# A change to a kernel

A Trainium2 kernel in Tile for eight cores. Each change is traced through the code before it is run; then its result is given, and at the end why.

## The inputs

From the reference program:

~~~python
D_MODEL = 2048
BATCH = 1
SEQ = 512
DEPTH = 1
N_META = 16
CHUNK = 64
META_PAD = CHUNK - N_META
MLSTM_HEADS = 8
QK_HEAD_DIM = D_MODEL // 16
V_HEAD_DIM = D_MODEL // 8
D_QK = MLSTM_HEADS * QK_HEAD_DIM
D_V = MLSTM_HEADS * V_HEAD_DIM
D_CONV = D_MODEL
CONV_WIDTH = 31
PEER_HEADS = 8
PEER_KEYS = 128
PEER_EXPERTS = PEER_KEYS * PEER_KEYS
PEER_TOPK = 16
PEER_QDIM = 256
PEER_HALF = PEER_QDIM // 2
PEER_BLOCK = 128
FORGET_BIAS = 3.0
LOG_ZERO_GATE = -1.0e4
EPS = 1e-6
SEG_SIZES = (D_QK, D_QK, D_V, D_V, MLSTM_HEADS, MLSTM_HEADS, MLSTM_HEADS, MLSTM_HEADS, 2 * D_CONV, 2 * D_MODEL)
SPLIT_POINTS = tuple(sum(SEG_SIZES[:i + 1]) for i in range(len(SEG_SIZES) - 1))
D_IN_TOTAL = sum(SEG_SIZES)
kernel_name = 'hybrid_mlstm_conformer_peer_encoder'
_drawn_inputs = setup_float32
def setup_float32(seed: int = 0) -> dict:
    key = jax.random.key(0)
    ks = jax.random.split(key, 20)
    def nrm(kk, shape, scale):
        return jax.random.normal(kk, shape, jnp.float32) * scale
    f_f0 = SPLIT_POINTS[4]
    f_b0 = SPLIT_POINTS[6]
    b_in = nrm(ks[4], (DEPTH, D_IN_TOTAL), 0.02)
    b_in = b_in.at[:, f_f0:f_f0 + MLSTM_HEADS].add(FORGET_BIAS).at[:, f_b0:f_b0 + MLSTM_HEADS].add(FORGET_BIAS)
    return {
        'x': nrm(ks[0], (BATCH, SEQ, D_MODEL), 1.0),
        'meta_tokens': nrm(ks[1], (N_META, D_MODEL), 1.0),
        'norm1_w': 1.0 + nrm(ks[2], (DEPTH, D_MODEL), 0.02),
        'w_in': nrm(ks[3], (DEPTH, D_MODEL, D_IN_TOTAL), D_MODEL ** -0.5),
        'b_in': b_in,
        'mlstm_norm_w': 1.0 + nrm(ks[5], (DEPTH, D_V), 0.02),
        'w_mlstm_out': nrm(ks[6], (DEPTH, D_V, D_MODEL), D_V ** -0.5),
        'conv_w': nrm(ks[7], (DEPTH, CONV_WIDTH, D_CONV), CONV_WIDTH ** -0.5),
        'conv_b': nrm(ks[8], (DEPTH, D_CONV), 0.02),
        'conv_ln_w': 1.0 + nrm(ks[9], (DEPTH, D_CONV), 0.02),
        'conv_ln_b': nrm(ks[10], (DEPTH, D_CONV), 0.02),
        'w_conv_out': nrm(ks[11], (DEPTH, D_CONV, D_MODEL), D_CONV ** -0.5),
        'b_conv_out': nrm(ks[12], (DEPTH, D_MODEL), 0.02),
        'w_o': nrm(ks[13], (DEPTH, D_MODEL, D_MODEL), D_MODEL ** -0.5),
        'norm2_w': 1.0 + nrm(ks[14], (DEPTH, D_MODEL), 0.02),
        'peer_w_q': nrm(ks[15], (DEPTH, D_MODEL, PEER_HEADS * PEER_QDIM), D_MODEL ** -0.5),
        'peer_sub_keys': nrm(ks[16], (DEPTH, 2, PEER_KEYS, PEER_HALF), PEER_HALF ** -0.5),
        'peer_u': nrm(ks[17], (DEPTH, PEER_EXPERTS, D_MODEL), D_MODEL ** -0.5),
        'peer_v': nrm(ks[18], (DEPTH, PEER_EXPERTS, D_MODEL), 0.5),
        'final_norm_w': 1.0 + nrm(ks[19], (D_MODEL,), 0.02),
    }
def setup_float32(seed=0):
    import zlib
    import numpy as np
    out = dict(_drawn_inputs(seed))
    spreads = {}
    factors = {}
    for name, (base, spread) in spreads.items():
        noise = np.random.default_rng([zlib.crc32(name.encode()), seed]).standard_normal(out[name].shape)
        drawn = base * np.exp(spread * noise) if base else spread * noise
        out[name] = jnp.asarray(drawn.astype(out[name].dtype))
    for name, factor in factors.items():
        out[name] = (out[name] * factor).astype(out[name].dtype)
    return out
def setup_inputs():
    return {k: jnp.asarray(v).astype(jnp.bfloat16) for k, v in setup_float32(0).items()}
~~~

## The kernel

This version passes the check below. Parts that the changes do not touch are left out, as marked.

~~~python
import concourse.bass as bass
from concourse import mybir
from concourse.kernels.custom_comms.mesh import tile_mesh_allgather_device, tile_mesh_alltoall_device
BF = mybir.dt.bfloat16
F32 = mybir.dt.float32
U16 = mybir.dt.uint16
A = mybir.AluOpType
AF = mybir.ActivationFunctionType
AX = mybir.AxisListType
ALL = ("core_a", "core_b", "hbm")
RG = [list(range(8))]
EPS = 1e-6
NM = 16
T = 512
TT = NM + T
D = 2048
KT = 16
OFF_Q, OFF_K, OFF_V, OFF_O, OFF_G4, OFF_A, OFF_GL, OFF_GA, OFF_GB = 0, 1024, 2048, 4096, 6144, 6176, 8224, 10272, 12320
def input_shard_spec():
    col = (None, None, ALL)
    vec = (None, ALL)
    return {
        "mlstm_norm_w": vec, "w_mlstm_out": col, "conv_w": col, "conv_b": vec, "conv_ln_w": vec,
        "conv_ln_b": vec, "w_conv_out": col, "b_conv_out": vec, "w_o": col, "norm2_w": vec,
        "x": (None, ALL, None), "peer_w_q": col, "peer_u": (None, ALL, None), "peer_v": (None, ALL, None),
    }
def kernel(tc, ins, outs):
    nc = tc.nc
    out = outs[0]
    pe, act, dve, pool, sp = nc.tensor, nc.scalar, nc.vector, nc.gpsimd, nc.sync
    pidS = sp.partition_id()
    pidV = dve.partition_id()
    P0 = tc.alloc_tile_pool(name="p0", bufs=1) if False else None
    import contextlib
    import itertools
    es = contextlib.ExitStack()
    P0 = es.enter_context(tc.sbuf_pool(name="p0", bufs=1))
    PS = es.enter_context(tc.psum_pool(name="ps", bufs=8))
    def bank(shape=(128, 512), dt=F32, name="bk"):
        return PS.tile(list(shape), dt, name=name, tag="bk")
    def sub(pool_, shape, dt, name, tag=None, bufs=None):
        kw = {}
        if tag:
            kw["tag"] = tag
        if bufs:
            kw["bufs"] = bufs
        return pool_.tile(list(shape), dt, name=name, **kw)
    ident = P0.tile([128, 128], BF, name="ident")
    identf = P0.tile([128, 128], F32, name="identf")
    onesb = P0.tile([128, 128], BF, name="onesb")
    onesf = P0.tile([128, 128], F32, name="onesf")
    selF = P0.tile([2, 128], F32, name="selF")
    selB = P0.tile([2, 128], F32, name="selB")
    epsc = P0.tile([128, 1], F32, name="epsc")
    mhalf = P0.tile([128, 1], F32, name="mhalf")
    cols = P0.tile([128, 26], F32, name="cols")
    cw = P0.tile([128, 2, 31], F32, name="cw")
    fwbc = P0.tile([128, 512], BF, name="fwbc")
    KTt = P0.tile([128, 2, 128], BF, name="KTt")
    ssum = P0.tile([128, 32], BF, name="ssum")
    qsel = P0.tile([128, 128], F32, name="qsel")
    sel24 = P0.tile([24, 128], BF, name="sel24")
    iotab = P0.tile([128, 128], BF, name="iotab")
    bif = P0.tile([2, 2], F32, name="bif")
    uv = [None] * 4
    ET = mybir.EngineType
    es_m = contextlib.ExitStack()
    es_m.enter_context(tc.manual_schedule(engines={ET.PE, ET.Activation, ET.DVE, ET.Pool, ET.SP}))
    bon2 = qsel
    bon3 = P0.tile([128, 128], F32, name="bon3")
    PW = es.enter_context(tc.sbuf_pool(name="puv", bufs=1, side="right"))
    def agbuf(name):
        return PA.tile([128, 8, 512], BF, name=name, tag="ag", bufs=3)
    def uvbuf(name, shape):
        return PW.tile(shape, BF, name=name, tag="uv", bufs=4)
    es1 = contextlib.ExitStack()
    P1 = es1.enter_context(tc.sbuf_pool(name="p1", bufs=1))
    xoR = P1.tile([128, 8, 2, 64], BF, name="xoR")
    xw = P1.tile([128, 2, 512], F32, name="xw")
    uTh = [P1.tile([128, 8, 2, 4, 64], BF, name=f"uT{g}") for g in range(2)]
    uM = P1.tile([128, KT, NM], BF, name="uM")
    gr = P1.tile([2, 8, 2, 64], F32, name="gr")
    def wbuf(name):
        return P1.tile([128, KT, 256], BF, name=name, tag="w", bufs=3)
    def proj(wt, c0, n=128, meta=False, gs=range(2), pm0=None):
        pm = pm0 or bank((128, 512))
        for g in (gs if len(gs) < 2 else (1, 0)):
            for k in range(8):
                kk = 8 * (k // 4) + 4 * g + k % 4
                pe.matmul(pm[0:n, :].rearrange("p (r t) -> p r t", t=64), lhsT=wt[:, kk, c0:c0 + n], rhs=uTh[g][:, :, k // 4, k % 4, :], start=(k == 0 and (g == 0 if len(gs) < 2 else g == 1)), stop=(k == 7 and (g == 1 if len(gs) < 2 else g == 0)), skip_group_check=True)
        return pm, (proj_meta(wt, c0, n) if meta else None)
    def proj_meta(wt, c0, n=128):
        pq = bank((128, NM))
        for k in range(KT):
            pe.matmul(pq[0:n, :], lhsT=wt[:, k, c0:c0 + n], rhs=uM[:, k, :], start=(k == 0), stop=(k == KT - 1))
        return pq
    w_in = ins["w_in"][0]
    def wslice(base, n):
        return w_in[:, bass.ds(pidS * n + base, n)].rearrange("(k p) n -> p k n", p=128)
    cq, ck, co, ca, cg, cga, cgb, ccb, clw, clb, cbo, cnw, cw2, cbv = 0, 1, 2, 4, 6, 8, 10, 12, 14, 16, 18, 20, 22, 24
    def col(c):
        return cols[:, c:c + 1]
    x = ins["x"][0]
    esE = contextlib.ExitStack()
    PE_ = esE.enter_context(tc.sbuf_pool(name="pe_", bufs=1, side="right", reuse_waits="tile"))
    with tc.sbuf_pool(name="px", bufs=1) as PX:
        bones = PX.tile([128, 128], F32, name="bones")
        xt = PX.tile([128, 1024], BF, name="xt")
        warm = PX.tile([128, 1], F32, name="warm")
        w1bc = PX.tile([128, 1024], BF, name="w1bc")
        mt = PX.tile([128, 256], BF, name="mt")
        wg32 = PX.tile([128, KT, 32], BF, name="wg32")
        rows = P1.tile([26, 128], BF, name="rows")
        big = P1.tile([2, 2], BF, name="big")
        cwr = P1.tile([31, 256], BF, name="cwr")
        skr = P1.tile([128, 2, 128], BF, name="skr")
        wgl = wbuf("wgl")
        wg = P1.tile([128, KT, 34], BF, name="wg")
        ssq = PX.tile([128, 6], F32, name="ssq")
        rst = PX.tile([128, 5], F32, name="rst")
        junk = PX.tile([128, 1024], BF, name="junk")
        xs = PX.tile([128, 1024], BF, name="xs")
        xm = PX.tile([128, 256], F32, name="xm")
        ux = PX.tile([128, KT, 64], BF, name="ux")
        uss = [PX.tile([128, 2, 4, 64], BF, name=f"us{g}") for g in range(2)]
        rowsN = PX.tile([16, 128], BF, name="rowsN")
        colsN = PX.tile([128, 16], F32, name="colsN")
        wgP = PX.tile([128, KT, 48], BF, name="wgP")
        gsb = PX.tile([16, 2, 64], F32, name="gsb")
        b_in = ins["b_in"]
        bb = b_in[0, OFF_A:OFF_A + 8192].rearrange("(s c) -> s c", c=2048)[:, bass.ds(pidS * 256, 256)]
        bg = b_in[0, OFF_G4:OFF_G4 + 32].rearrange("(d g h) -> d g h", d=2, g=2)
        for e in range(2):
            sp.dma_start(out=xt[64 * e:64 * e + 64, :], in_=x[:, 1024 * e:1024 * e + 1024])
        for e in range(2):
            sp.dma_start(out=w1bc[64 * e:64 * e + 64, :], in_=ins["norm1_w"][0:1, 1024 * e:1024 * e + 1024].broadcast_to([64, 1024]))
        sp.dma_start(out=wgl[:], in_=wslice(OFF_GL, 256))
        for s_ in range(4):
            sp.dma_start(out=rows[4 + 2 * s_:6 + 2 * s_, :], in_=bb[s_].rearrange("(a p) -> a p", p=128))
        sp.dma_start(out=rows[0:2, :], in_=b_in[0, OFF_Q:OFF_Q + 2048].rearrange("(s c) -> s c", c=1024)[:, bass.ds(pidS * 128, 128)])
        sp.dma_start(out=rows[2:4, :], in_=b_in[0, bass.ds(pidS * 256 + OFF_O, 256)].rearrange("(a p) -> a p", p=128))
        sp.dma_start(out=rows[24:26, :], in_=b_in[0, bass.ds(pidS * 256 + OFF_V, 256)].rearrange("(a p) -> a p", p=128))
        for g in range(2):
            sp.dma_start(out=big[:, g:g + 1], in_=bg[:, g, bass.ds(pidS, 1)])
        vecs = ("conv_b", "conv_ln_w", "conv_ln_b", "b_conv_out", "mlstm_norm_w", "norm2_w")
        for q_, nm in enumerate(vecs[3:]):
            sp.dma_start(out=rows[18 + 2 * q_:20 + 2 * q_, :], in_=ins[nm][0, :].rearrange("(a p) -> a p", p=128))
        sp.dma_start(out=cwr[:], in_=ins["conv_w"][0])
        sp.dma_start(out=skr[:], in_=ins["peer_sub_keys"][0].rearrange("h k d -> k h d"))
        dve.memset(mhalf[:], -0.5)
        dve.memset(onesf[:], 1.0)
        dve.memset(onesb[:], 1.0)
        dve.memset(epsc[:], EPS)
        dve.memset(wg[:], 0.0)
        dve.memset(wgP[:], 0.0)
        pool.affine_select(out=identf[:], in_=onesf[:], pattern=[[-1, 128]], base=0, channel_multiplier=1, compare_op=A.is_equal, fill=0.0)
        pool.affine_select(out=bon2[:], in_=onesf[:], pattern=[[-1, 128]], base=64, channel_multiplier=1, compare_op=A.is_equal, fill=0.0)
        pool.affine_select(out=bon3[:], in_=onesf[:], pattern=[[-1, 128]], base=-64, channel_multiplier=1, compare_op=A.is_equal, fill=0.0)
        pool.dma_start(out=mt[:], in_=ins["meta_tokens"][:, :].rearrange("t (e c) -> (t e) c", c=256))
        pool.dma_start(out=wg32[:], in_=w_in[:, OFF_G4:OFF_G4 + 32].rearrange("(k p) n -> p k n", p=128))
        dve.tensor_copy(out=ident[:], in_=identf[:])
        dve.tensor_tensor(out=bon2[:], in0=bon2[:], in1=bon3[:], op=A.add)
        dve.tensor_tensor(out=bon2[:], in0=bon2[:], in1=identf[:], op=A.add)
        pool.affine_select(out=bones[:].rearrange("p (t e) -> p t e", e=8), in_=onesf[:].rearrange("p (t e) -> p t e", e=8), pattern=[[-8, 16], [0, 8]], base=0, channel_multiplier=1, compare_op=A.is_ge, fill=0.0)
        pool.affine_select(out=bones[:].rearrange("p (t e) -> p t e", e=8), in_=bones[:].rearrange("p (t e) -> p t e", e=8), pattern=[[8, 16], [0, 8]], base=7, channel_multiplier=-1, compare_op=A.is_ge, fill=0.0)
        act.activation(out=warm[:], in_=mhalf[:], func=AF.Square)
        act.activation(out=junk[:], in_=xt[:], func=AF.Square, accum_out=ssq[:, 0:1])
        act.activation(out=junk[:, 0:256], in_=mt[:], func=AF.Square, accum_out=ssq[:, 4:5])
        act.dma_start(out=rowsN[:], in_=ins["norm1_w"][0, :].rearrange("(a p) -> a p", p=128))
        for q_, nm in enumerate(vecs[:3]):
            act.dma_start(out=rows[12 + 2 * q_:14 + 2 * q_, :], in_=ins[nm][0, :].rearrange("(a p) -> a p", p=128))
        for c_, bo in ((0, bon2), (4, bones)):
            mp = bank((128, 2))
            pe.matmul(mp[:, 0:1], lhsT=bo[:], rhs=ssq[:, c_:c_ + 1], start=True, stop=True)
            dve.tensor_scalar(out=ssq[:, c_ + 1:c_ + 2], in0=mp[:, 0:1], scalar1=1.0 / D, scalar2=EPS, op0=A.mult, op1=A.add)
            pool.tensor_tensor(out=rst[:, c_:c_ + 1], in0=ssq[:, c_ + 1:c_ + 2], in1=mhalf[:], op=A.pow)
        for g in range(2):
            h = slice(512 * g, 512 * g + 512)
            dve.scalar_tensor_tensor(out=xs[:, h], in0=xt[:, h], scalar=rst[:, 0:1], in1=w1bc[:, h], op0=A.mult, op1=A.mult)
        wgv = wg32[:].rearrange("p k (d g h) -> p k d g h", d=2, g=2)
        for g in range(2):
            pool.tensor_copy(out=wgP[:, :, 32 * g:32 * g + 16].rearrange("p k (h d) -> p k d h", d=2), in_=wgv[:, :, :, g, :])
        for g in range(2):
            pt = bank((128, 4, 128), BF)
            for kk in range(4):
                k = 4 * g + kk
                pe.transpose(out=pt[:, kk, :], in_=xs[:, 128 * k:128 * k + 128], identity=ident[:])
            for e in range(2):
                (act.copy if e == 0 else dve.tensor_copy)(out=uss[g][:, e], in_=pt[:, :, 64 * e:64 * e + 64])
        gps = bank((48, 64))
        for kk in range(KT):
            pe.matmul(gps[:], lhsT=wgP[:, kk, :], rhs=uss[kk // 4 % 2][:, kk // 8, kk % 4, :], start=(kk == 0), stop=(kk == KT - 1))
        for g in range(2):
            act.copy(out=gsb[:, g, :], in_=gps[32 * g:32 * g + 16, :])
        with tc.collective(replica_groups=RG, shared_outs=[uTh[0][:], uTh[1][:], gr[:]], sems=3) as cc_:
            inc = {}
            inc[0] = cc_.remote_dma_broadcast_einops(uTh[0][:], uss[0][:], remote_sem=cc_.sems[0], repeat="R p e k t -> S p R e k t")
            inc[2] = cc_.remote_dma_broadcast_einops(gr[:], gsb[:], remote_sem=cc_.sems[2], rearrange="R (S d) g t -> S d R g t")
            inc[1] = cc_.remote_dma_broadcast_einops(uTh[1][:], uss[1][:], remote_sem=cc_.sems[1], repeat="R p e k t -> S p R e k t")
            for g, dst in ((0, uTh[0]), (2, gr), (1, uTh[1])):
                cc_.wait_inc(cc_.sems[g], inc[g], acquire=[dst[:]])
        dve.tensor_scalar(out=xm[:], in0=mt[:], scalar1=rst[:, 4:5], scalar2=None, op0=A.mult)
        dve.tensor_copy(out=wg[:, :, 0:2], in_=wgv[:, :, :, 0, bass.ds(pidV, 1)].rearrange("p k d o -> p k (d o)"))
        dve.tensor_copy(out=wg[:, :, 32:34], in_=wgv[:, :, :, 1, bass.ds(pidV, 1)].rearrange("p k d o -> p k (d o)"))
        for g in range(2):
            pt = bank((128, 4, 128), BF)
            for kk in range(4):
                k = 4 * g + kk
                pe.transpose(out=pt[:, kk, :], in_=xt[:, 128 * k:128 * k + 128], identity=ident[:])
            (act.copy if g == 0 else dve.tensor_copy)(
                out=ux[:].rearrange("p (e k) t -> p e k t", e=2)[:, :, 4 * g:4 * g + 4, :],
                in_=pt[:].rearrange("p k (e t) -> p e k t", e=2),
            )
        ptm = bank((128, 2, 128))
        for h in range(2):
            pe.transpose(out=ptm[:, h, :], in_=xm[:, 128 * h:128 * h + 128], identity=identf[:])
        pt = bank((128, 16), BF)
        pe.transpose(out=pt[:], in_=rowsN[:], identity=ident[0:16, 0:16])
        dve.tensor_copy(out=colsN[:], in_=pt[:])
        dve.tensor_tensor(
            out=uM[:].rearrange("p (e h) t -> p e h t", h=2),
            in0=ptm[:].rearrange("p h (t e) -> p e h t", e=8),
            in1=colsN[:].rearrange("p (e h) -> p e h", h=2).unsqueeze(3).broadcast_to([128, 8, 2, NM]),
            op=A.mult,
        )
        act.activation(out=warm[:], in_=mhalf[:], func=AF.Softplus)
        pq = proj_meta(wg, 0, 34)
        pw = bank()
        for _ in range(5):
            pe.matmul(pw[:].rearrange("p (a b) -> p a b", a=4), lhsT=onesb[:], rhs=onesb[:].unsqueeze(1).broadcast_to([128, 4, 128]), start=True, stop=True)
        wa = wbuf("wa")
        wqk = wbuf("wqk")
        for w_ in (wa, wqk):
            pool.tensor_copy(out=w_[0:1, 0, 0:256], in_=uss[1][0:1, 0, :, :].rearrange("p a b -> p (a b)"))
        sp.dma_start(out=wa[:], in_=wslice(OFF_A, 256))
        sp.dma_start(out=wqk[:, :, 0:128], in_=wslice(OFF_Q, 128))
        sp.dma_start(out=wqk[:, :, 128:256], in_=wslice(OFF_K, 128))
        tile_mesh_alltoall_device(tc, xoR[:], ux[:], "R p (S a) t -> S p R a t", replica_groups=RG)
        dve.tensor_scalar(out=selF[:], in0=onesf[0:2, :], scalar1=-1.0, scalar2=None, op0=A.mult)
        pool.affine_select(out=selB[:], in_=selF[:], pattern=[[0, 128]], base=-1, channel_multiplier=1, compare_op=A.is_equal, fill=0.0)
        pool.affine_select(out=selF[:], in_=selF[:], pattern=[[0, 128]], base=0, channel_multiplier=1, compare_op=A.is_equal, fill=0.0)
        dve.tensor_copy(out=bif[:], in_=big[:])
        dve.tensor_scalar(out=bif[:, 1:2], in0=bif[:, 1:2], scalar1=-1.0, scalar2=None, op0=A.mult)
        def row(name):
            return PE_.tile([2, TT], F32, name=name, tag="row", bufs=6)
        Ir = row("Ir")
        nl = row("nl")
        act.activation(out=nl[:, 0:NM], in_=pq[32:34, :], func=AF.Softplus, scale=-1.0, bias=bif[:, 1:2])
        act.activation(out=nl[:, NM:TT].rearrange("p (r t) -> p r t", t=64), in_=gr[:, :, 1, :], func=AF.Softplus, scale=-1.0, bias=bif[:, 1:2])
        act.activation(out=Ir[:, 0:NM], in_=pq[0:2, :], func=AF.Identity, bias=bif[:, 0:1])
        act.activation(out=Ir[:, NM:TT].rearrange("p (r t) -> p r t", t=64), in_=gr[:, :, 0, :], func=AF.Identity, bias=bif[:, 0:1])
        RA = PE_.tile([128, TT], F32, name="RA")
        dve.memset(RA[:], 0.0)
        def scans(rev):
            d0 = 32 if rev else 0
            def v(t):
                return t[:, ::-1] if rev else t[:]
            Fc = row("Fc")
            dve.tensor_tensor_scan(out=v(Fc), data0=onesf[0:2, 0:1].broadcast_to([2, TT]), data1=v(nl), initial=0.0, op0=A.mult, op1=A.subtract)
            ar = RA[d0:d0 + 2, :]
            dve.tensor_tensor(out=ar, in0=Ir[:], in1=Fc[:], op=A.subtract)
            Mr = row("Mr")
            av = ar[:, ::-1] if rev else ar
            dve.tensor_tensor_scan(out=v(Mr), data0=av, data1=av, initial=0.0, op0=A.max, op1=A.max)
            dve.tensor_tensor(out=RA[64 + d0:66 + d0, :], in0=Fc[:], in1=Mr[:], op=A.add)
            return Mr
        sc_f = scans(False)
        lpm = [proj(wgl, 128 * a, 128, gs=[0])[0] for a in range(2)]
        pt = bank((128, 26), BF)
        pe.transpose(out=pt[:], in_=rows[:], identity=ident[0:26, 0:26])
        dve.tensor_copy(out=cols[:], in_=pt[:])
        pt = bank((128, 2, 32), BF)
        for a in range(2):
            pe.transpose(out=pt[:, a, 0:31], in_=cwr[:, 128 * a:128 * a + 128], identity=ident[0:31, 0:31])
        dve.tensor_copy(out=cw[:], in_=pt[:, :, 0:31])
    PM = es1.enter_context(tc.sbuf_pool(name="pm", bufs=1, reuse_waits="tile"))
    def f2k(name):
        return PM.tile([128, 512], F32, name=name, tag="f2k", bufs=6)
    def b1k(name, bufs=5):
        return PM.tile([128, 512], BF, name=name, tag="b1k", bufs=bufs)
    def load_u(j):
        uv[j] = uvbuf(f"ut{j}", [128, KT, 512])
        sp.dma_start_transpose(out=uv[j][:], in_=ins["peer_u"][0, 512 * j:512 * j + 512, :])
    load_u(0)
    wv = wbuf("wv")
    sp.dma_start(out=wv[:], in_=wslice(OFF_V, 256))
    load_u(1)
    wo_ = wbuf("wo_")
    sp.dma_start(out=wo_[:], in_=wslice(OFF_O, 256))
    load_u(2)
    load_u(3)
    wgb = wbuf("wgb")
    sp.dma_start(out=wgb[:], in_=wslice(OFF_GB, 256))
    NPE, NPO, NP0 = 5, 14, 5
    dgs = []
    for k in range(NPE):
        dg = PE_.tile([128, 128], BF, name="dg", tag="dg", bufs=NPE)
        pool.tensor_scalar(out=dg[:], in0=ident[:], scalar1=cw[:, 1, k:k + 1], scalar2=None, op0=A.mult)
        dgs.append(dg)
    c2 = [PM.tile([128, 512], F32, name=f"cc{a}") for a in range(2)]
    cps, sgs = [], []
    for a in range(2):
        cp = PE_.tile([128, TT + 30], BF, name="cp", tag="cp", bufs=2)
        dve.memset(cp[:, 0:15], 0.0)
        dve.memset(cp[:, 15 + TT:30 + TT], 0.0)
        cps.append(cp)
    def conv_gate(a):
        gm, gq = proj(wgl, 128 * a, 128, True, [1], lpm[a])
        sg = PE_.tile([128, TT], F32, name="sg", tag="sg", bufs=2)
        act.activation(out=sg[:, 0:NM], in_=gq[:], func=AF.Sigmoid, bias=col(cg + a))
        act.activation(out=sg[:, NM:TT], in_=gm[:], func=AF.Sigmoid, bias=col(cg + a))
        sgs.append(sg)
    def conv_in(a):
        am, aq = proj(wa, 128 * a, 128, True)
        cp = cps[a]
        return lambda: (
            dve.scalar_tensor_tensor(out=cp[:, 15:15 + NM], in0=aq[:], scalar=col(ca + a), in1=sgs[a][:, 0:NM], op0=A.add, op1=A.mult),
            dve.scalar_tensor_tensor(out=cp[:, 15 + NM:15 + TT], in0=am[:], scalar=col(ca + a), in1=sgs[a][:, NM:TT], op0=A.add, op1=A.mult),
        )
    conv_gate(0)
    sc_b = scans(True)
    ci0 = conv_in(0)
# ... lines 323 to 328 left out
    def pool_taps(a, ks):
        for k in ks:
            first = k == (0 if a == 0 else NPE)
            tp = c2[a] if first else f2k("tp")
            x_ = cps[a][:, NM + k:NM + k + 512]
            if first:
                act.activation(out=tp[:], in_=x_, func=AF.Identity, scale=cw[:, a, k:k + 1], bias=col(ccb + a))
            else:
                act.activation(out=tp[:], in_=x_, func=AF.Copy, scale=cw[:, a, k:k + 1])
                pool.tensor_tensor(out=c2[a][:], in0=c2[a][:], in1=tp[:], op=A.add)
    cB = f2k("cB")
    cB1 = f2k("cB1")
    def tap(a, k, ac, first=False):
        x_ = cps[a][:, NM + k:NM + k + 512]
        if first:
            dve.tensor_scalar(out=ac[:], in0=x_, scalar1=cw[:, a, k:k + 1], scalar2=None, op0=A.mult)
        else:
            dve.scalar_tensor_tensor(out=ac[:], in0=x_, scalar=cw[:, a, k:k + 1], in1=ac[:], op0=A.mult, op1=A.add)
    pool_taps(0, range(NP0))
    act.copy(out=KTt[:], in_=pkt[:])
    K1 = NPE + NPO
    for k in range(NP0, NP0 + 6):
        tap(0, k, cB, k == NP0)
    ci1()
    t1 = list(range(K1, 31))
    for n, k in enumerate(range(NP0 + 6, 31)):
        if t1:
            tap(1, t1[0], cB1, t1[0] == K1)
            t1.pop(0)
            tap(0, k, cB)
        else:
            tap(0, k, c2[0] if n % 2 else cB)
    assert not t1
    acol = P1.tile([128, 10], F32, name="acol")
    nb = {}
    emc = P1.tile([128, 8], F32, name="emc")
    LS = -0.5 * 4.852030263919617
    def gate_row(d, sel, Mr):
        pb = bank()
        pe.matmul(pb[:], lhsT=sel[:], rhs=Mr[:, NM:TT], start=True, stop=True)
        nbt = PE_.tile([128, 512], F32, name=f"nb{d}")
        act.copy(out=nbt[:], in_=pb[:])
        nb[d] = nbt
    qT = P1.tile([128, 512], BF, name="qT")
# ... lines 373 to 388 left out
    kTt = P1.tile([128, TT], BF, name="kTt")
# ... lines 390 to 398 left out
    def score(j):
        n, c0 = (128, NM + 128 * j) if j < 4 else (NM, 0)
        sps = bank()
        pe.matmul(sps[0:n, :], lhsT=kTt[:, c0:c0 + n], rhs=qT[:], start=True, stop=True)
        spsd[j] = sps
    def decay(j):
        n = 128 if j < 4 else NM
        sps = spsd[j]
        lo = 128 * j if j < 4 else 0
        df = f2k("df")
        act.activation(out=df[0:n, lo:512], in_=nb["f"][0:n, lo:512], func=AF.Exp, bias=acol[0:n, j:j + 1])
        if j < 4:
            pool.affine_select(out=df[:, lo:lo + 128], in_=df[:, lo:lo + 128], pattern=[[1, 128]], base=0, channel_multiplier=-1, compare_op=A.is_ge, fill=0.0)
        pf = PE_.tile([128, 512], BF, name="pf", tag="pf", bufs=5)
        dve.tensor_tensor(out=pf[0:n, lo:512], in0=sps[0:n, lo:512], in1=df[0:n, lo:512], op=A.mult)
        Pf[j] = pf
        if j < 4:
# ... lines 416 to 419 left out
            pb_ = PE_.tile([128, 512], BF, name="pb_", tag="pb", bufs=4)
            dve.tensor_tensor(out=pb_[:, 0:hi], in0=sps[:, 0:hi], in1=db[:, 0:hi], op=A.mult)
            Pb[j] = pb_
    Vs = P1.tile([128, 5, 256], BF, name="Vs")
    vts = []
    def v_evac(v, vm, vq):
        vT = b1k("vT")
        act.activation(out=vT[:], in_=vm[:], func=AF.Identity, bias=col(cbv + v))
        vTm = P1.tile([128, NM], BF, name=f"vTm{v}")
        act.activation(out=vTm[:], in_=vq[:], func=AF.Identity, bias=col(cbv + v))
        vts.append((vT, vTm))
    def v_tr(v):
        vT, vTm = vts[v]
        pt = bank((128, 5, 128), BF)
        for j in range(4):
            pe.transpose(out=pt[:, j, :], in_=vT[:, 128 * j:128 * j + 128], identity=ident[:])
        pe.transpose(out=pt[0:NM, 4, :], in_=vTm[:], identity=ident[:])
        act.copy(out=Vs[:, 0:4, 128 * v:128 * v + 128], in_=pt[:, 0:4, :])
        act.copy(out=Vs[0:NM, 4, 128 * v:128 * v + 128], in_=pt[0:NM, 4, :])
    for j in (4, 0, 1, 2, 3):
        score(j)
# ... lines 441 to 458 left out
    def bcast_cols(ct_, n):
        hl = P1.tile([128, 2, 8], BF, name="hl", tag="hl", bufs=2)
        dve.tensor_copy(out=hl[:, 0, 0:n], in_=ct_[:, 0:n])
        dve.tensor_tensor(out=hl[:, 1, 0:n], in0=ct_[:, 0:n], in1=hl[:, 0, 0:n], op=A.subtract)
        def run():
            res_ = []
            for di in range(n // 4):
                rb_ = bank((128, 4, 128))
                for i in range(4):
                    for h in range(2):
                        pe.matmul(rb_[:, i, :], lhsT=hl[:, h, 4 * di + i:4 * di + i + 1].broadcast_to([128, 128]), rhs=ident[:], start=(h == 0), stop=(h == 1), skip_group_check=True)
                res_.append(rb_[:].rearrange("p a b -> p (a b)"))
            return res_
        return run
    dcp = bank((128, 8))
    for di, Pd in ((0, Pf), (1, Pb)):
        for i in range(4):
            js = [4] + list(range(i + 1)) if di == 0 else list(range(i, 4))
            for idx, j in enumerate(js):
                n = 128 if j < 4 else NM
                pe.matmul(dcp[:, 4 * di + i:4 * di + i + 1], lhsT=Pd[j][0:n, 128 * i:128 * i + 128], rhs=onesb[0:n, 0:1], start=(idx == 0), stop=(idx == len(js) - 1), skip_group_check=True)
    statp = bank((128, 8))
    for s_ in range(2):
        for i in range(4):
            for a in range(2):
                pe.matmul(statp[:, 4 * s_ + i:4 * s_ + i + 1], lhsT=cvs[a][s_][:, 128 * i:128 * i + 128], rhs=onesb[:, 0:1], start=(a == 0), stop=(a == 1), skip_group_check=True)
    v_tr(1)
    dnc = P1.tile([128, 8], F32, name="dnc")
# ... lines 487 to 489 left out
    stat = P1.tile([128, 8], F32, name="stat")
    act.copy(out=stat[:], in_=statp[:])
    stall = P1.tile([128, 8, 8], F32, name="stall")
    tile_mesh_allgather_device(tc, stall[:], stat[:], "R p s -> S p R s", replica_groups=RG)
    wga = wbuf("wga")
    pool.tensor_copy(out=wga[0:1, 0, 0:8], in_=stall[0:1, 0, :])
    sp.dma_start(out=wga[:], in_=wslice(OFF_GA, 256))
    dn_run = bcast_cols(dnc, 8)
    nums = {}
    for d, order, Pd in (("f", (4, 0, 1, 2, 3), Pf), ("b", (3, 2, 1, 0), Pb)):
        for v in range(2):
            nm_ = bank()
            for idx, j in enumerate(order):
                n = 128 if j < 4 else NM
                lo, hi = (0, 512)
                if d == "f" and j < 4:
# ... lines 506 to 510 left out
        if d == "f":
            dns = {}
            for d_, rb_ in zip("fb", dn_run()):
                dn = f2k("dn")
                act.copy(out=dn[:], in_=rb_)
                dns[d_] = dn
    om0, _ = proj(wo_, 0)
    lnc = P1.tile([128, 8], F32, name="lnc")
    lnr = P1.tile([128, 8], F32, name="lnr")
# ... lines 520 to 526 left out
    for v in range(2):
        hs_ = PM.tile([128, 512], F32, name=f"hsum{v}")
# ... lines 529 to 544 left out
    PA = es.enter_context(tc.sbuf_pool(name="pag", bufs=1, side="right", reuse_waits="tile"))
    uAll = PA.tile([128, KT, 512], BF, name="uAll")
    cAll_ = [agbuf(f"cAll{a}") for a in range(2)]
    wcv = PA.tile([128, KT, 256], BF, name="wcv", tag="ag", bufs=3)
    sp.dma_start(out=wcv[:], in_=ins["w_conv_out"][0].rearrange("(k p) n -> p k n", p=128))
    sos = [PM.tile([128, 512], F32, name=f"so{v}", tag="so", bufs=2) for v in range(2)]
    act.activation(out=sos[0][:], in_=om0[:], func=AF.Sigmoid, bias=col(co))
# ... lines 552 to 558 left out
    def y_in(a, part):
        y, sy = ys[a]
        if part == 0:
            dve.tensor_tensor(out=y[:], in0=c2[a][:], in1=lnR, op=A.mult)
            dve.tensor_tensor(out=y[:], in0=y[:], in1=lnM, op=A.add)
        else:
            dve.tensor_scalar(out=y[:], in0=y[:], scalar1=col(clw + a), scalar2=col(clb + a), op0=A.mult, op1=A.add)
            act.activation(out=sy[:], in_=y[:], func=AF.Sigmoid)
    rsc = P1.tile([128, 4], F32, name="rsc")
# ... lines 568 to 573 left out
    def c_out(a):
        sc = b1k("sc")
        dve.tensor_tensor(out=sc[:], in0=ys[a][0][:], in1=ys[a][1][:], op=A.mult)
        g_ = cAll_[a]
        tile_mesh_allgather_device(tc, g_[:], sc[:], "R p t -> S p R t", replica_groups=RG)
        cAll.append(g_)
    def h_out(v):
        h_ = f2k("hn_")
        dve.scalar_tensor_tensor(out=h_[:], in0=hsum[v][:], scalar=col(cnw + v), in1=rsh, op0=A.mult, op1=A.mult)
        ho = b1k("ho")
        dve.tensor_tensor(out=ho[:], in0=h_[:], in1=sos[v][:], op=A.mult)
        g_ = uAll[:, 8 * v:8 * v + 8, :]
        tile_mesh_allgather_device(tc, g_, ho[:], "R p t -> S p R t", replica_groups=RG)
        hAll.append(g_)
    sgb = [PM.tile([128, 2, 512], F32, name="sgb")]
    sga = [PM.tile([128, 2, 512], F32, name="sga")]
    def gate_proj(s_, wt, cc0, v):
        gm, _ = proj(wt, 128 * v)
        act.activation(out=s_[:, v, :], in_=gm[:], func=AF.Sigmoid, bias=col(cc0 + v))
    c_out(0)
    y_in(1, 1)
# ... lines 595 to 603 left out
    pool.tensor_copy(out=wml[0:1, 0, 0:256], in_=hAll[1][0:1, 0, 0:256])
    sp.dma_start(out=wml[:], in_=ins["w_mlstm_out"][0].rearrange("(k p) n -> p k n", p=128))
    for c in range(2):
        pool.tensor_scalar(out=xw[:, c, :].rearrange("p (r t) -> p r t", t=64), in0=xoR[:, :, c, :], scalar1=col(cw2 + c), scalar2=None, op0=A.mult)
    gate_proj(sga[0], wga, cga, 0)
    gate_proj(sga[0], wga, cga, 1)
    def load_w(nm):
        w = wbuf("w_" + nm)
        sp.dma_start(out=w[:], in_=ins[nm][0].rearrange("(k p) n -> p k n", p=128))
        return w
    wout = load_w("w_o")
    wpq = load_w("peer_w_q")
    def gather2(th, src, fill):
        t_ = TH[th]
        uv_ = uAll[:, :, t_].rearrange("p (r a) t -> p r a t", a=2)
        with tc.collective(replica_groups=RG, shared_outs=[uAll[:, :, t_]], sems=2) as cc_:
            inc = []
            for m in range(2):
                fill(m)
                inc.append(cc_.remote_dma_broadcast_einops(uv_[:, :, m, :], src[:, m, 0:t_.stop - t_.start], remote_sem=cc_.sems[m], repeat="R p t -> S p R t"))
            for m in range(2):
                cc_.wait_inc(cc_.sems[m], inc[m], acquire=[uv_[:, :, m, :]])
    TH = (slice(0, 320), slice(320, 512))
    TR = (slice(0, 5), slice(5, 8))
    def gmm(w, rhs, n):
        res_ = []
        for m in range(2):
            ps_ = bank()
            for k in range(16):
                a, r_ = k // 8, k % 8
                pe.matmul(ps_[:, 0:n], lhsT=w[:, 2 * r_ + a, 128 * m:128 * m + 128], rhs=rhs(a, r_), start=(k == 0), stop=(k == 15), skip_group_check=True)
            res_.append(ps_)
        return res_
    for th in range(2):
# ... lines 638 to 646 left out
        mg = PM.tile([128, 2, 320], BF, name="mg", tag="so", bufs=2)
        def fill_m(m):
            t2 = f2k("t2")
            dve.tensor_tensor(out=t2[:, 0:n], in0=ya[m][:, 0:n], in1=sga[0][:, m, t_], op=A.mult)
            dve.tensor_tensor(out=mg[:, m, 0:n], in0=t2[:, 0:n], in1=t1s[m][:, 0:n], op=A.add)
        gather2(th, mg, fill_m)
    h1 = PM.tile([128, 2, 512], BF, name="h1")
    sqs = [b1k(f"sq1{m}") for m in range(2)]
    for th in range(2):
# ... lines 656 to 658 left out
        hw = PM.tile([128, 2, 320], BF, name="hw", tag="so", bufs=2)
        gather2(th, hw, lambda m: dve.scalar_tensor_tensor(out=hw[:, m, 0:n], in0=hp[m][:, 0:n], scalar=col(cw2 + m), in1=xw[:, m, t_], op0=A.mult, op1=A.add))
        for m in range(2):
            h1f = f2k("h1f")
            dve.tensor_tensor(out=h1f[:, 0:n].rearrange("p (r t) -> p r t", t=64), in0=hp[m][:, 0:n].rearrange("p (r t) -> p r t", t=64), in1=xoR[:, TR[th], m, :], op=A.add)
            act.activation(out=sqs[m][:, t_], in_=h1f[:, 0:n], func=AF.Square)
            act.copy(out=h1[:, m, t_], in_=h1f[:, 0:n])
    late = agbuf("late")
    h1tok = late[:, 6:8, :].rearrange("p a (b c) -> p (a b) c", c=256)
    sqc = late[:, 4, 0:8].bitcast(F32)
    sq8 = late[:, 4, 64:128].bitcast(F32).rearrange("p (r s) -> p r s", s=4)
    for th in range(2):
# ... lines 671 to 673 left out
        if th == 0:
            rcp = bank((128, 4))
            for i in range(4):
                for m in range(2):
                    pe.matmul(rcp[:, i:i + 1], lhsT=sqs[m][:, 128 * i:128 * i + 128], rhs=onesb[:, 0:1], start=(m == 0), stop=(m == 1), skip_group_check=True)
            act.copy(out=sqc, in_=rcp[:])
            tile_mesh_allgather_device(tc, sq8, sqc, "R p s -> S p R s", replica_groups=RG)
        for m in range(2):
            act.copy(out=late[:, m, t_], in_=ps_[m][:, 0:n])
            dve.tensor_tensor(out=late[:, 2 + m, t_], in0=ps_[m][:, 0:n], in1=late[:, m, t_], op=A.subtract)
    qp = [(late[:, m, :], late[:, 2 + m, :]) for m in range(2)]
    for i in range(4):
        pt = bank((128, 2, 128), BF)
        for m in range(2):
            pe.transpose(out=pt[:, m, :], in_=h1[:, m, 128 * i:128 * i + 128], identity=ident[:])
        act.copy(out=h1tok[:, i, :], in_=pt[:].rearrange("p a b -> p (a b)"))
    es_m.close()
    es1.close()
    es2 = contextlib.ExitStack()
    P2 = es2.enter_context(tc.sbuf_pool(name="p2", bufs=1, reuse_waits="tile"))
    gz = P2.tile([128, 16, 512], BF, name="gz")
    PR = es2.enter_context(tc.sbuf_pool(name="pr", bufs=1, reuse_waits="tile"))
    scr = PA.tile([128, 32, 128], BF, name="scr", tag="ag", bufs=3)
    scrf = scr[:].rearrange("p a b -> p (a b)").bitcast(F32)
    RR = scrf[0:48, 512:1024]
    rcol = PR.tile([128, 4], F32, name="rcol")
    rhl = PR.tile([128, 2, 4], BF, name="rhl")
    rbc = PR.tile([128, 512], F32, name="rbc")
# ... lines 702 to 704 left out
    for q in range(4):
        sp.dma_start(out=fwbc[32 * q:32 * q + 32, :], in_=ins["final_norm_w"][512 * q:512 * q + 512].unsqueeze(0).broadcast_to([32, 512]))
    pool.affine_select(out=sel24[:], in_=onesb[0:24, :], pattern=[[3, 8], [0, 16]], base=2, channel_multiplier=-1, compare_op=A.is_ge, fill=0.0)
    pool.affine_select(out=sel24[:], in_=sel24[:], pattern=[[-3, 8], [0, 16]], base=0, channel_multiplier=1, compare_op=A.is_ge, fill=0.0)
    pool.iota(iotab[:], [[1, 128]], base=0, channel_multiplier=0, allow_small_or_imprecise_dtypes=True)
    spt = PA.tile([128, 8, 512], BF, name="spt", tag="ag", bufs=3)
    sp3 = spt[:, 0:3, :]
    S0r = PR.tile([24, 16, 512], BF, name="S0r")
    RJ = PR.tile([128, 3, 512], F32, name="RJ")
    Jp = PR.tile([128, 512, 2], BF, name="Jp")
    e1b = PR.tile([128, 512], BF, name="e1b")
    routed = []
    for i in range(4):
# ... lines 718 to 724 left out
        def rt(shape, name, dt=F32, bufs=2):
            return PR.tile(shape, dt, name=name, tag=name, bufs=bufs)
# ... lines 727 to 769 left out
    def pay_t(i):
        pay, s0 = routed[i]
        pt = bank()
        pe.transpose(out=pt[:, 0:128], in_=s0[:], identity=identf[:])
        pe.transpose(out=pt[0:48, 128:256], in_=pay[:], identity=identf[:])
        c0 = slice(128 * i, 128 * i + 128)
        act.copy(out=RR[:, c0], in_=pt[0:48, 128:256])
        res = PR.tile([128, 128], F32, name="res", tag="res", bufs=1)
        act.copy(out=sp3[:, 0, c0], in_=pt[:, 0:128])
        dve.tensor_tensor(out=res[:], in0=pt[:, 0:128], in1=sp3[:, 0, c0], op=A.subtract)
        pool.tensor_copy(out=sp3[:, 1, c0], in_=res[:])
        pool.tensor_tensor(out=sp3[:, 2, c0], in0=res[:], in1=sp3[:, 1, c0], op=A.subtract)
    def exchange():
        with tc.collective(replica_groups=RG, shared_outs=[RJ[:]], sems=1) as cc_:
            tot = 0
            for f in range(3):
                tot += cc_.remote_dma_broadcast_einops(RJ[:, f, :], RR[16 * f:16 * f + 16, :], remote_sem=cc_.sems[0], repeat="R b t -> S (R b) t")
            cc_.wait_inc(cc_.sems[0], tot, acquire=[RJ[:]])
        tile_mesh_alltoall_device(tc, S0r[:], sp3, "R (S i) f t -> S (R f) i t", replica_groups=RG)
        dve.tensor_copy(out=Jp[:], in_=RJ[:, 0, :].unsqueeze(2).broadcast_to([128, 512, 2]))
        act.copy(out=e1b[:], in_=RJ[:, 2, :])
    def rstd_rows():
        bcp = bank((128, 4, 128))
        for i in range(4):
            for h in range(2):
                pe.matmul(bcp[:, i, :], lhsT=rhl[:, h, i:i + 1].broadcast_to([128, 128]), rhs=ident[:], start=(h == 0), stop=(h == 1), skip_group_check=True)
        act.copy(out=rbc[:], in_=bcp[:].rearrange("p a b -> p (a b)"))
    vv_ = []
    def load_v(j, eng):
        t_ = uvbuf(f"vv{j}", [128, 4, D])
        if j == 0:
            pool.tensor_copy(out=t_[0:1, 0, 0:512], in_=S0r[0:1, 0, :])
        eng.dma_start(out=t_[:], in_=ins["peer_v"][0, 512 * j:512 * j + 512, :].rearrange("(i p) n -> p i n", p=128))
        vv_.append(t_)
    Aws, Gts = {}, {}
    def gate_a(i, gs=range(4)):
        c0 = slice(128 * i, 128 * i + 128)
        if i not in Aws:
            Aws[i] = PR.tile([128, 16, 128], BF, name="Aw", tag="Aw", bufs=2)
            Gts[i] = PR.tile([128, 16, 128], BF, name="Gt", tag="Gt", bufs=2)
        Aw = Aws[i]
        for g in gs:
            sp_i = bank((128, 4, 128))
            pe.matmul(sp_i[:], lhsT=sel24[:], rhs=S0r[:, 4 * g:4 * g + 4, c0], start=True, stop=True)
            mk = PR.tile([128, 4, 128], BF, name="mk", tag="mk", bufs=4)
            dve.tensor_tensor(out=mk[:], in0=sp_i[:], in1=RJ[:, 1, c0].unsqueeze(1).broadcast_to([128, 4, 128]), op=A.is_ge)
            e0 = PR.tile([128, 4, 128], BF, name="e0", tag="e0", bufs=4)
# ... lines 817 to 819 left out
    def gate_g(i, c):
        t0 = 128 * i + 32 * c
        Bt = PA.tile([128, 32, 128], BF, name="Bt", tag="ag", bufs=3)
# ... lines 823 to 829 left out
        for t in range(32):
            pe.matmul(gp[:, t, :], lhsT=Bt[:, t, :], rhs=Aws[i][:, :, 32 * c + t], start=True, stop=True, skip_group_check=True)
        act.copy(out=Gts[i][:, :, 32 * c:32 * c + 32], in_=gp[:].rearrange("p t i -> p i t"))
    def gate_act(i, cs=range(4), e0_=0, e1_=16):
        c0 = slice(128 * i + 32 * cs[0], 128 * i + 32 * cs[-1] + 32)
        dve.tensor_tensor(out=gz[:, e0_:e1_, c0], in0=gz[:, e0_:e1_, c0], in1=Gts[i][:, e0_:e1_, 32 * cs[0]:32 * cs[-1] + 32], op=A.mult)
    def z_block(i):
        zp = bank()
        u_ = uv[i // 4]
        for k in range(KT):
            pe.matmul(zp[:], lhsT=u_[:, k, 128 * (i % 4):128 * (i % 4) + 128], rhs=uAll[:, k, :], start=(k == 0), stop=(k == KT - 1))
        zps[i] = zp
    def z_act(i):
        zs = PR.tile([128, 512], BF, name="zs", tag="zs", bufs=2)
        dve.tensor_tensor(out=zs[:], in0=zps[i][:], in1=rbc[:], op=A.mult)
        act.activation(out=gz[:, i, :], in_=zs[:], func=AF.Gelu_apprx_tanh)
    zps = {}
    s16 = PR.tile([128, 16], F32, name="s16")
    q32 = PR.tile([128, 32], F32, name="q32")
    hooks = {
        1: lambda: pay_t(0), 2: lambda: pay_t(1), 3: lambda: pay_t(2),
        4: lambda: (pay_t(3), exchange(), load_v(0, sp)),
        7: lambda: (gate_a(0), load_v(1, sp)), 8: lambda: gate_a(1),
        9: lambda: gate_g(0, 0), 10: lambda: gate_g(0, 1),
        11: lambda: (load_v(2, sp), gate_g(0, 2)), 12: lambda: gate_g(0, 3),
        13: lambda: (gate_a(2), gate_g(1, 0)), 14: lambda: (gate_act(0, range(4), 0, 12), gate_g(1, 1), gate_g(1, 2)),
        15: lambda: (gate_act(0, range(4), 12, 16), load_v(3, sp), gate_g(1, 3)),
    }
    for i in range(16):
# ... lines 859 to 870 left out
    def evac(pc_, q, ob):
        if q % 2:
            act.copy(out=pc_[:, 512 * q:512 * q + 512], in_=ob[:])
        else:
            dve.tensor_copy(out=pc_[:, 512 * q:512 * q + 512], in_=ob[:])
    def vmm(ob, i, q, e):
        pe.matmul(ob[:], lhsT=gz[:, e, 128 * i:128 * i + 128], rhs=vv_[e // 4][:, e % 4, 512 * q:512 * q + 512], start=(e == 0), stop=(e == 15), skip_group_check=True)
    def send(i, pc_):
        own = pc_[:, bass.ds(pidV * 256, 256)]
        dve.tensor_tensor(out=own, in0=own, in1=h1tok[:, i, :], op=A.add)
        rc = P3.tile([128, D], BF, name="rc", tag="rc", bufs=1)
        tile_mesh_alltoall_device(tc, rc[:], pc_[:], "R (S t) n -> S (R t) n", replica_groups=RG)
        fin[i] = rc
    fin = {}
    def final1(i):
        rc = fin[i]
        fp = bank()
        for q in range(4):
            pe.matmul(fp[32 * q:32 * q + 32, :], lhsT=ssum[:], rhs=rc[:, 512 * q:512 * q + 512], start=True, stop=True, skip_group_check=True)
        yo = P3.tile([128, 512], BF, name="yo", tag="yo", bufs=2)
        sv_ = P3.tile([128, 2], F32, name="sv_", tag="sv_", bufs=2)
        act.activation(out=yo[:], in_=fp[:], func=AF.Square, accum_out=sv_[:, 0:1])
        fin[i] = (fp, sv_, yo)
    def final2(i):
# ... lines 895 to 898 left out
        rs_ = P3.tile([128, 1], F32, name="rs_", tag="rs_", bufs=2)
        pool.tensor_tensor(out=rs_[:], in0=sv_[:, 1:2], in1=mhalf[:], op=A.pow)
        dve.scalar_tensor_tensor(out=yo[:], in0=fp[:], scalar=rs_[:, 0:1], in1=fwbc[:], op0=A.mult, op1=A.mult)
        fo = P3.tile([128, D], BF, name="fo", tag="fo", bufs=1)
        parts = ((0, 1, 2, 3),) if i < 3 else ((0, 1), (2, 3))
        with tc.collective(replica_groups=RG, shared_outs=[fo[:]], sems=len(parts)) as cc_:
            tots = []
# ... lines 906 to 912 left out
        for qs in parts:
            sp.dma_start(out=out[0, 128 * i:128 * i + 128, 512 * qs[0]:512 * qs[-1] + 512], in_=fo[:, 512 * qs[0]:512 * qs[-1] + 512])
    def send_q(q, pc_, rc):
        tile_mesh_alltoall_device(tc, rc[:, 512 * q:512 * q + 512], pc_[:, 512 * q:512 * q + 512], "R (S t) n -> S (R t) n", replica_groups=RG)
    for i in range(4):
        if i == 3:
            hpad = P3.tile([128, D], BF, name="hpad", tag="pc_", bufs=2)
            pool.memset(hpad[:], 0.0)
            dve.tensor_copy(out=hpad[:, bass.ds(pidV * 256, 256)], in_=h1tok[:, 3, :])
            rc3 = P3.tile([128, D], BF, name="rc", tag="rc", bufs=1)
        pc_ = P3.tile([128, D], BF, name="pc_", tag="pc_", bufs=2)
        if i == 0:
            obs = [bank() for _ in range(4)]
            for e0_, e1_ in ((0, 12), (12, 16)):
                for q in range(4):
                    for e in range(e0_, e1_):
                        vmm(obs[q], i, q, e)
                    if e1_ == 16:
                        evac(pc_, q, obs[q])
                    else:
                        if q == 0:
                            gate_act(1)
# ... lines 935 to 937 left out
            gate_act(2)
        else:
            for q in range(4):
                ob = bank()
# ... lines 942 to 947 left out
                if i == 3:
                    dve.tensor_tensor(out=pc_[:, 512 * q:512 * q + 512], in0=ob[:], in1=hpad[:, 512 * q:512 * q + 512], op=A.add)
                    send_q(q, pc_, rc3)
                else:
                    evac(pc_, q, ob)
                if i == 1:
# ... lines 954 to 963 left out
~~~

## The check

Each version is built for the chip and then run in the instruction-level simulator with its race detector on. The run must end, and the outputs must be finite and agree with the reference within bounds. A version can fail by a data race, a semaphore race, a deadlock, NaN or inf, wrong values, a read of memory that it has not written, or a refusal by the build. The simulator fills memory that was never written with NaN and refuses most reads of bytes that still belong to an earlier tile. Tile gives a tile its slot at its first write; tiles of one tag take their slots in the order in which the code first writes them, while other ready work may be reordered; a deadlock over slots is found when the kernel is built.

## Change 1, to the kernel above

~~~diff
--- before.py
+++ after.py
@@ -134,18 +134,16 @@
             sp.dma_start(out=xt[64 * e:64 * e + 64, :], in_=x[:, 1024 * e:1024 * e + 1024])
         for e in range(2):
             sp.dma_start(out=w1bc[64 * e:64 * e + 64, :], in_=ins["norm1_w"][0:1, 1024 * e:1024 * e + 1024].broadcast_to([64, 1024]))
+        sp.dma_start(out=rows[4:12, :].rearrange("(s a) p -> s a p", a=2), in_=bb.rearrange("s (a p) -> s a p", p=128))
+        sp.dma_start(out=big[:], in_=bg[:, :, bass.ds(pidS, 1)].rearrange("d g h -> d (g h)"))
         sp.dma_start(out=wgl[:], in_=wslice(OFF_GL, 256))
-        for s_ in range(4):
-            sp.dma_start(out=rows[4 + 2 * s_:6 + 2 * s_, :], in_=bb[s_].rearrange("(a p) -> a p", p=128))
         sp.dma_start(out=rows[0:2, :], in_=b_in[0, OFF_Q:OFF_Q + 2048].rearrange("(s c) -> s c", c=1024)[:, bass.ds(pidS * 128, 128)])
         sp.dma_start(out=rows[2:4, :], in_=b_in[0, bass.ds(pidS * 256 + OFF_O, 256)].rearrange("(a p) -> a p", p=128))
         sp.dma_start(out=rows[24:26, :], in_=b_in[0, bass.ds(pidS * 256 + OFF_V, 256)].rearrange("(a p) -> a p", p=128))
-        for g in range(2):
-            sp.dma_start(out=big[:, g:g + 1], in_=bg[:, g, bass.ds(pidS, 1)])
+        sp.dma_start(out=cwr[:], in_=ins["conv_w"][0])
         vecs = ("conv_b", "conv_ln_w", "conv_ln_b", "b_conv_out", "mlstm_norm_w", "norm2_w")
         for q_, nm in enumerate(vecs[3:]):
             sp.dma_start(out=rows[18 + 2 * q_:20 + 2 * q_, :], in_=ins[nm][0, :].rearrange("(a p) -> a p", p=128))
-        sp.dma_start(out=cwr[:], in_=ins["conv_w"][0])
         sp.dma_start(out=skr[:], in_=ins["peer_sub_keys"][0].rearrange("h k d -> k h d"))
         dve.memset(mhalf[:], -0.5)
         dve.memset(onesf[:], 1.0)
@@ -166,20 +164,21 @@
         act.activation(out=warm[:], in_=mhalf[:], func=AF.Square)
         act.activation(out=junk[:], in_=xt[:], func=AF.Square, accum_out=ssq[:, 0:1])
         act.activation(out=junk[:, 0:256], in_=mt[:], func=AF.Square, accum_out=ssq[:, 4:5])
-        act.dma_start(out=rowsN[:], in_=ins["norm1_w"][0, :].rearrange("(a p) -> a p", p=128))
-        for q_, nm in enumerate(vecs[:3]):
-            act.dma_start(out=rows[12 + 2 * q_:14 + 2 * q_, :], in_=ins[nm][0, :].rearrange("(a p) -> a p", p=128))
+        pool.dma_start(out=rowsN[:], in_=ins["norm1_w"][0, :].rearrange("(a p) -> a p", p=128))
+        pool.dma_start(out=rows[12:14, :], in_=ins[vecs[0]][0, :].rearrange("(a p) -> a p", p=128))
         for c_, bo in ((0, bon2), (4, bones)):
             mp = bank((128, 2))
             pe.matmul(mp[:, 0:1], lhsT=bo[:], rhs=ssq[:, c_:c_ + 1], start=True, stop=True)
             dve.tensor_scalar(out=ssq[:, c_ + 1:c_ + 2], in0=mp[:, 0:1], scalar1=1.0 / D, scalar2=EPS, op0=A.mult, op1=A.add)
             pool.tensor_tensor(out=rst[:, c_:c_ + 1], in0=ssq[:, c_ + 1:c_ + 2], in1=mhalf[:], op=A.pow)
+        for q_ in (1, 2):
+            pool.dma_start(out=rows[12 + 2 * q_:14 + 2 * q_, :], in_=ins[vecs[q_]][0, :].rearrange("(a p) -> a p", p=128))
+        wgv = wg32[:].rearrange("p k (d g h) -> p k d g h", d=2, g=2)
+        for g in range(2):
+            act.copy(out=wgP[:, :, 32 * g:32 * g + 16].rearrange("p k (h d) -> p k d h", d=2), in_=wgv[:, :, :, g, :])
         for g in range(2):
             h = slice(512 * g, 512 * g + 512)
             dve.scalar_tensor_tensor(out=xs[:, h], in0=xt[:, h], scalar=rst[:, 0:1], in1=w1bc[:, h], op0=A.mult, op1=A.mult)
-        wgv = wg32[:].rearrange("p k (d g h) -> p k d g h", d=2, g=2)
-        for g in range(2):
-            pool.tensor_copy(out=wgP[:, :, 32 * g:32 * g + 16].rearrange("p k (h d) -> p k d h", d=2), in_=wgv[:, :, :, g, :])
         for g in range(2):
             pt = bank((128, 4, 128), BF)
             for kk in range(4):
~~~

### Trace

1. Hunks in order.
   - SP queue: four DMAs into `rows[4 + 2 * s_:6 + 2 * s_, :]` become one DMA into `rows[4:12, :].rearrange("(s a) p -> s a p", a=2)` from `bb.rearrange("s (a p) -> s a p", p=128)`.
   - SP queue: two DMAs into `big[:, g:g + 1]` become one into `big[:]`.
   - SP queue: `wgl` moves behind both, and `cwr` moves ahead of the `vecs[3:]` loads.
   - `rowsN` and `rows[12:14]` move from the Activation queue to the Pool queue, ahead of the statistics loop.
   - `rows[14:16]` and `rows[16:18]` move to the Pool queue, after that loop.
   - The two `wgP` copies move from Pool to ScalarE, ahead of the `xs` products.
   - No PSUM bank, pool tag, tile size or collective semaphore changes.

2. Coverage of `rows`, which is [26, 128] bf16. By intended names, the new DMA writes rows 4 to 11. The others write 0:2, 2:4, 24:26, 18:24 (three pairs), 12:14, 14:16 and 16:18. That is all 26, each once, if every DMA reaches the partitions its slice names.

3. Values intended for rows 4 to 11. `bb` is [4, 256]: segment s starts at `OFF_A + 2048*s` plus `pidS*256`. For s=0, a=0 the source is elements 0..127 of segment A, meant for row 4; for a=1, 128..255, meant for row 5. A middle trip is s=2, a=0: segment GA, row 8. The last is s=3, a=1: segment GB, row 11. The old code gave `4 + 2*s_ + a`, so the intended mapping is unchanged. `col(ca)`, `col(cg)`, `col(cga)` and `col(cgb)` at 4, 6, 8, 10 agree.

4. Does the destination pattern address those partitions? `rows[4:12, :]` is one partition dim of 8 and one free dim of 128. After the split the dims are s (count 4, step two rows), a (count 2, step one row) and p (count 128, step 1). The partition axis is now spread over two dims, and `a`, which is not the leading one, steps a whole partition. The Trainium skill's DMA page ("DMA: Bandwidth & Descriptors") describes this case: an SBUF-side pattern whose non-leading dim steps whole partitions builds and runs, but the partition comes from dim 0 only and later steps are applied inside that partition's row.

5. By that rule, walk the trips. Dim 0 visits partitions 4, 6, 8, 10. At a=0 each gets its 256 bytes in place. At a=1 the step of one row, 128 bf16 elements or 256 bytes, stays in the same partition, past the end of its row of `rows`. So s=0, a=1 lands in partition 4 beyond the tile, s=2, a=1 in partition 8 beyond the tile, and s=3, a=1 in partition 10 beyond the tile. Rows 5, 7, 9 and 11 receive nothing.

6. Is there another writer of rows 5, 7, 9, 11? The four removed DMAs were the only ones; no memset of `rows` is printed, and none of the ranges in step 2 other than 4:12 contains them. Their first reader is `pe.transpose(out=pt[:], in_=rows[:], identity=ident[0:26, 0:26])`, which reads all 26 partitions. It would read four partitions never written, with the stray 1 KiB in whatever follows `rows` in P1.

7. Can the split escape the rule because s and a are adjacent? Steps 2 and 1 with counts 4 and 2 describe the same set as step 1 with count 8, so a lowering that fuses the dims on the destination alone would be right. The source cannot be fused the same way: s steps 2048 and a steps 128. The printed call hands over [4, 2, 128] on both sides, and no printed line fuses it. The Trainium skill does not say that adjacent dims are fused. The suspicion stays open on the side of a fault, with this doubt.

8. `big`. `bg` is (d, g, h) with steps 16, 8, 1. After `bass.ds(pidS, 1)` h has count 1, so (g h) is one dim of count 2 and step 8, and the source is [2, 2]. `big` has d on its partition dim and g on its free dim, so only dim 0 steps partitions. big[d, g] receives element 16d + 8g + pid, as the old pair of loads did. The last dim is strided, so four two-byte descriptors result; that is slow but legal.

9. `cwr` and `wgl` only change place on the queue. Their destinations are whole tiles with partition as dim 0. Readers `proj(wgl, ...)` and the `cwr` transpose come later, and Tile's waits track the tile, not the place on the queue.

10. Pool DMAs. `rowsN` is [16, 128], from 2048 elements; `rows[12 + 2 * q_:14 + 2 * q_, :]` with q_=1, 2 gives 14:16 and 16:18. All are bf16 to bf16 with dim 0 over partitions. `vecs` is defined on the lines above. Completion is tracked by DMA semaphore, so the transposes of `rowsN` and `rows` wait for the data. Their Pool neighbours, the two `pow` instructions, touch `rst` and `ssq` only. No cycle appears: these DMAs wait on no consumer.

11. `wgP` on ScalarE. Input is `wgv[:, :, :, g, :]`, (p, k, d, h) = (128, 16, 2, 8); output is `wgP[:, :, 32*g:32*g+16]` seen as (p, k, d, h) with d step 1 and h step 2. Both are SBUF with three free dims, so the start-plus-four-dims form holds them. For g=0 columns 0..15 are filled, for g=1 columns 32..47; 16..31 keep the zero of `dve.memset(wgP[:], 0.0)`, issued earlier. bf16 passes through fp32 and back exactly.

12. Order around those copies. `wgv` is now defined before its first use and is still visible to the later `wg` copies. ScalarE waits on the `wg32` DMA, which Pool issued before and which waits on nothing from ScalarE. The next ScalarE work, evacuating `uss[0]`, waits behind it but feeds none of its inputs. `gps` reads `wgP` after both copies through tracked dependencies. This closes.

13. Weighing. Everything except the merged `rows` load traces clean. That load carries a partition step in a non-leading dim, for which the stated addressing leaves rows 5, 7, 9, 11 unwritten and sends bytes past the tile. The first meeting is likely the out-of-tile write, an access outside owned memory. The forecast is that failure, with real doubt from step 7: if the two adjacent partition dims are fused into one of count 8, the version passes.

Verdict before the run: it reads memory that it has not written, or goes out of bounds (chance of passing: 46 in 100).

### Result

The version read memory that it had not written, or went out of bounds.

~~~text
concourse.bass_interp.WorkerFailure: Worker process crashed during simulation: 1 (exit code 1), 2 (exit code 1), 3 (exit code 1), 4 (exit code 1), 5 (exit code 1), 6 (exit code 1), 7 (exit code 1), 8 (exit code 1)
Worker 1 raised ValueError: rows_148: access pattern [[256, 4], [1, 256]] at element offset 512, with 2-byte elements, spans bytes [0, 512) of each partition, counted from the tensor's first byte there, but the tensor's bytes there are [0, 256). On trn2 a run past the end does not wrap into the next partition: it lands on whatever is allocated after the tensor in the same one. Keep the access inside the tensor, or allocate one tensor that covers the whole range
(The other workers' errors are in this exception's `raised`, and on stderr.)
~~~

## Trying a fix

Steps 4 and 5 found this: [[256, 4], [1, 256]] at offset 512 is `rows[4:12, :]` split by `a`, spanning 512 bytes where `rows` holds 256. The repair must give each load one partition dim; `rows[4 + 2 * s_:6 + 2 * s_, :]` does, in a form the passing kernel used.

~~~diff
--- before.py
+++ after.py
@@ -135,5 +135,6 @@
         for e in range(2):
             sp.dma_start(out=w1bc[64 * e:64 * e + 64, :], in_=ins["norm1_w"][0:1, 1024 * e:1024 * e + 1024].broadcast_to([64, 1024]))
-        sp.dma_start(out=rows[4:12, :].rearrange("(s a) p -> s a p", a=2), in_=bb.rearrange("s (a p) -> s a p", p=128))
+        for s_ in range(4):
+            sp.dma_start(out=rows[4 + 2 * s_:6 + 2 * s_, :], in_=bb[s_].rearrange("(a p) -> a p", p=128))
         sp.dma_start(out=big[:], in_=bg[:, :, bass.ds(pidS, 1)].rearrange("d g h -> d (g h)"))
         sp.dma_start(out=wgl[:], in_=wslice(OFF_GL, 256))
~~~

Each of the four loads steps partitions only in dim 0 and stays within 256 bytes, so rows 4 to 11 are all written before the transpose. They keep their new place ahead of `wgl`. No tile or semaphore is added. The remaining risk is a fault that the early stop hid, in the merged `big` load, the Pool loads or the ScalarE copies into `wgP`; all trace clean, so a pass is likely. Chance of passing: 92 in 100.

The patched version passed the check.

The run confirms that the patched version, with four loads into rows 4 to 11, passes; it was not run on a chip. The patch cures the fault and adds no order beyond the loads themselves. It gives up the merging of those four loads into one, but keeps their earlier place and the other moves of the change. Those moves passed together, and no run tested one alone. No other printed `dma_start` has an SBUF destination whose partition axis is split over two dims.

## Why change 1 failed

The Trainium skill's page "DMA: Bandwidth & Descriptors" gives the deciding rule: an SBUF-side pattern takes its partition from dim 0 only, and later dims run on inside that partition. The passing kernel looped over `s_`, so each `bb[s_]` load had `a` alone on dim 0.

A chip would meet the same fault: the page records such stray accesses as measured on trn2, and rows 5, 7, 9 and 11 would stay unloaded (not run).

The trace in hindsight. Steps 4 and 5 decided it and hold.

Step 10 says too little where the `pow` instructions "touch `rst` and `ssq` only": each also reads `mhalf`, as `in1=mhalf[:]`. Nothing hangs on it.

Step 7's doubt, whether s and a are fused into a dim of count 8, is settled: the printed pattern keeps s with count 4 and joins a with p. Step 13's likely first meeting, the out-of-tile DMA, is confirmed, so step 6's transpose over unwritten rows was not reached. Step 13's finding that the rest traces clean agrees with the pass of the patched version. No step rested on left-out lines.

To carry over. When a rearrange splits the partition axis on the SBUF side of a DMA, source or destination, check that only dim 0 of that pattern steps partitions, and that the later dims together stay within the tile's bytes per partition. A destination walked through a DGE shape register is exempt from the first check.
